# A change to a kernel

A Trainium2 kernel in raw Bass. Each change is traced through the code before it is run; then its result is given, and at the end why.

## The inputs

From the reference program:

~~~python
D_MODEL = 1024
BATCH = 1
SEQ = 256
DEPTH = 1
HEAD_DIM = 64
SWA_Q_HEADS = 8
SWA_KV_HEADS = 2
SWA_GROUP = SWA_Q_HEADS // SWA_KV_HEADS
WINDOW = 128
DIFF_HEADS = 4
DIFF_V_DIM = 2 * HEAD_DIM
SWA_WIDTH = SWA_Q_HEADS * HEAD_DIM
DIFF_WIDTH = DIFF_HEADS * DIFF_V_DIM
MIX_WIDTH = SWA_WIDTH + DIFF_WIDTH
QA_COLS = SWA_Q_HEADS * HEAD_DIM
KA_COLS = SWA_KV_HEADS * HEAD_DIM
VA_COLS = SWA_KV_HEADS * HEAD_DIM
QB_COLS = DIFF_HEADS * 2 * HEAD_DIM
KB_COLS = DIFF_HEADS * 2 * HEAD_DIM
VB_COLS = DIFF_HEADS * DIFF_V_DIM
IN_COLS = QA_COLS + KA_COLS + VA_COLS + QB_COLS + KB_COLS + VB_COLS
IN_SPLITS = (QA_COLS, QA_COLS + KA_COLS, QA_COLS + KA_COLS + VA_COLS,
             QA_COLS + KA_COLS + VA_COLS + QB_COLS,
             QA_COLS + KA_COLS + VA_COLS + QB_COLS + KB_COLS)
Q_BLOCK = 128
D_FF = 4 * D_MODEL
CONV_WIDTH = 3
EPS = 1e-6
N_HEADS_DIL = 8
N_HEADS_SB = 8
D_DIL = N_HEADS_DIL * HEAD_DIM
D_SB = N_HEADS_SB * HEAD_DIM
D_MIX = D_DIL + D_SB
def setup_inputs(seed=0):
    out = dict(first_inputs(seed))
    for name, value in second_inputs(seed + 1).items():
        if name != "x":
            out[name + "_2"] = value
    return out
def setup_inputs(seed=0):
    import zlib
    import numpy as np
    out = dict(_drawn_inputs(seed))
    spreads = {}
    factors = {'diff_lq1': 8.0,
     'conv_b': 3.266,
     'b_ada_2': 3.531,
     'g_mix_2': 8.0,
     'g_dil_out_2': 8.0,
     'g_sb_out_2': 8.0,
     'g_ffn_2': 7.718,
     'g_final_2': 2.86}
    for name, (base, spread) in spreads.items():
        noise = np.random.default_rng([zlib.crc32(name.encode()), seed]).standard_normal(out[name].shape)
        drawn = base * np.exp(spread * noise) if base else spread * noise
        out[name] = __import__('jax').numpy.asarray(drawn.astype(out[name].dtype))
    for name, factor in factors.items():
        out[name] = (out[name] * factor).astype(out[name].dtype)
    return out
~~~

## The kernel

This version passes the check below. Parts that the changes do not touch are left out, as marked.

~~~python
import math
from contextlib import ExitStack
import numpy as np
import concourse.bass as bass
from concourse import mybir
def alibi_slopes(n):
    def pow2(m):
        return [2.0 ** (-8.0 * (i + 1) / m) for i in range(m)]
    if math.log2(n).is_integer():
        return pow2(n)
    c = 2 ** int(math.floor(math.log2(n)))
    return sorted(pow2(c) + pow2(2 * c)[0::2][: n - c], reverse=True)
def two_block_kernel(nc, a, out):
# ... lines 14 to 21 left out
    P = 128
    D = a["x"].shape[2]
    S = a["x"].shape[1]
    T = S // P
    KD = D // P
    HD = 64
    HALF = 512
# ... lines 29 to 31 left out
    NEXP = a["w_gate_2"].shape[1]
    FE = a["w_gate_2"].shape[3]
    KE = FE // P
# ... lines 35 to 40 left out
    ADA_W = 1024
# ... lines 42 to 48 left out
    SWA_Q, SWA_KV, DIFF_H, DIL_H, SB_H, WINDOW = 8, 2, 4, 8, 8, 128
# ... lines 50 to 52 left out
    LANES = 3
    SLOT_N = 2 * LANES
    SLOT_W = 4096
    N_IN = 0
    IN_CHUNKS = -(-a["w_in"].shape[2] // HALF)
    N_OUT = N_IN + IN_CHUNKS
# ... lines 59 to 61 left out
    N_OUT2 = N_IN2 + IN2_CHUNKS
# ... lines 63 to 68 left out
    with ctx:
        places = {}
        def sb(name, shape, dt=f32):
# ... lines 72 to 74 left out
        def rounded_view(name, shape):
            return nc.alloc_sbuf_tensor_at(name + "_r", shape, f32r, offset=places[name])
        def sem(name):
            return ctx.enter_context(nc.semaphore(name))
        ring = sb("ring", [P, SLOT_N, SLOT_W])
        x = sb("x_tok", [P, T, D])
        hn = sb("hn", [P, T, D])
        hT = sb("hT", [P, KD, S])
        mix = sb("mix", [P, T, D])
        scratch = sb("scratch", [P, 7168])
        kT = sb("kT", [P, 8, S])
        vt = sb("v_tok", [P, T, D])
        bias = sb("bias", [P, 12, S])
        post_attn = sb("post_attn", [P, D])
        post_ffn = sb("post_ffn", [P, D])
        final_g = sb("final_g", [P, D])
        vec = sb("vec", [P, 3, P])
        ident = sb("ident", [P, P])
        from_here = sb("from_here", [P, P])
        before = sb("before", [P, P])
# ... lines 95 to 109 left out
        ms = cell(10)
# ... lines 111 to 119 stand in the diff
        nm = cell(2 * T, 8)
# ... lines 121 to 133 left out
        subc = cell(1)
# ... lines 135 to 139 left out
        PT = scratch[:, 6144:7168].rearrange("p (r n) -> p r n", r=2)
        ada = scratch[:, 0:ADA]
        halves_of_kT = kT[:, :, :].rearrange("p (b k) s -> p b (k s)", b=2)
# ... lines 143 to 151 stand in the diff
        junk = final_g[:, :]
        rows2 = kT[:, :, :].rearrange("p (t k) s -> p t (k s)", t=T)
# ... lines 154 to 171 left out
        el, el2, first = (piece(T, NEXP) for _ in range(3))
# ... lines 173 to 201 left out
        PS = [ctx.enter_context(nc.psum_tensor(f"bank{i}", [P, HALF], f32)) for i in range(8)]
        R_C, R_PRE, R_FPRE, R_MIX, R_FFN, R_SWA, R_DIL, R_SB, R_SUB = 0, 8, 16, 24, 32, 40, 44, 48, 52
# ... lines 204 to 223 left out
        s_wlo = sem("s_wlo")
# ... lines 225 to 238 stand in the diff
        s_sc = [sem("s_sc1"), sem("s_sc2")]
        s_log = [sem("s_log1"), sem("s_log2")]
# ... lines 241 to 251 left out
        s_proj = [sem("s_proj1"), sem("s_proj2")]
        s_half = sem("s_half")
        s_xsum = sem("s_xsum")
        s_sq = [sem("s_sq1"), sem("s_sq2"), sem("s_sq3")]
# ... lines 256 to 264 left out
        s_rfree = sem("s_rfree")
# ... lines 266 to 316 left out
        def split_view(lane, n=HALF):
            return [ring_r[:, place, :].rearrange("p (k n) -> p k n", n=n) for place in (LANES + lane, lane)]
        def split_part(n, part):
            lane = n % LANES
            def view(tensor, place):
                if n == N_IN + IN_CHUNKS - 1:
                    tiles = tensor[:, place, :].rearrange("p (k n) -> p k n", n=HALF)
                    return tiles[:, part * KD // 2:(part + 1) * KD // 2, 0:S]
                return tensor[:, place, part * SLOT_W // 2:(part + 1) * SLOT_W // 2]
            return view(ring, lane), view(ring_r, LANES + lane), view(ring_r, lane)
        QB0 = SWA_Q * HD + 2 * SWA_KV * HD
# ... lines 328 to 338 stand in the diff
            items2 += [(3 * part, "q", ("pair", j * P, 8 * mine + 2 * j)) for j in range(4)]
            items2 += [(3 * part + 1, "k", (j * P, 4 * mine + j)) for j in range(4)]
            items2 += [(3 * part + 2, "vt", (t, HALF * mine)) for t in range(T)]
        ITEMS = [items1, items2]
        AHEAD = [6, 10]
        def item_bank(blk, n):
# ... lines 345 to 354 stand in the diff
            if n < N_OUT:
                return s_gemm[0], 1 + max(m for m, it in enumerate(items1) if it[0] <= n - N_IN)
# ... lines 357 to 384 left out
        UNITS = [units1, units2]
# ... lines 386 to 390 left out
        def out_bank(u):
            return PS[(6 if u["kind"] == "dil" else 4) + u["t"]]
# ... lines 393 to 399 stand in the diff
        def finishes(blk):
# ... lines 401 to 404 left out
        def taken(blk, kind, where, bank):
# ... lines 406 to 412 left out
            if kind == "v":
                _, cw, c0 = where
# ... lines 415 to 420 stand in the diff
            w_in = a["w_in"].rearrange("o (k p) n -> p (o k) n", p=P)
# ... lines 422 to 429 left out
            def load(slot, src, free):
                if free is not None:
                    sp.wait_ge(*free)
                dst = ring[:, slot, :].rearrange("p (k n) -> p k n", k=src.shape[1])
                if src.shape[2] < dst.shape[2]:
                    dst = dst[:, :, 0:src.shape[2]]
                sp.dma_start(dst, src).then_inc(loaded[slot], 16)
            def straight(n, src):
                load(n % LANES, src, consumed(n - LANES) if n >= LANES else None)
            xr = a["x"].rearrange("o (t p) d -> p (o t) d", p=P)
            for t in range(T):
                sp.dma_start(x[:, t, :], xr[:, t, :]).then_inc(s_x[t], 16)
            raw = chunk_view(0)
# ... lines 443 to 452 stand in the diff
            for c in range(2):
# ... lines 454 to 475 left out
            def extra_load(m):
                src = (w_gate[:, 2, :, :], w_gate[:, 3, :, :], w_eup[:, 2, :, :])[m]
                for n, (k0, place) in enumerate(EXTRA[m]):
                    k1 = EXTRA[m][n + 1][0] if n + 1 < len(EXTRA[m]) else KD
                    sp.dma_start(place[:, 0:k1 - k0, :], src[:, k0:k1, :]).then_inc(s_extra[m], 16)
            def extra_down(e):
                for n, (k0, place) in enumerate(EXTRA_DOWN[e]):
# ... lines 483 to 489 stand in the diff
            sp.wait_ge(s_proj[1], 2 * T)
            sp.wait_ge(s_mixed, 1)
            extra_load(1)
            sp.wait_ge(s_back, 4)
# ... lines 494 to 498 left out
            sp.wait_ge(s_eg, 2)
# ... lines 500 to 529 left out
        def _(pool):
            step = [0]
            norms = [0]
            def inverse_roots(count):
                for _ in range(count):
                    first, w = ROOTS[norms[0]]
                    norms[0] += 1
                    pool.wait_ge(s_ms, norms[0])
                    pool.tensor_tensor(rstd[:, first:first + w], ms[:, first:first + w], minus_half[:, 0:w],
                                       ALU.pow).then_inc(s_rs, 1)
            def then(ins):
                step[0] += 1
                ins.then_inc(s_pool, 1)
                pool.wait_ge(s_pool, step[0])
# ... lines 544 to 569 left out
            pool.affine_select(out=bias[:, 0:SWA_Q, :], in_=bias[:, 0:SWA_Q, :], compare_op=ALU.is_ge, fill=NEG,
                               base=WINDOW - 1 - P, pattern=[[0, SWA_Q], [1, S]],
# ... lines 572 to 581 stand in the diff
                    pool.wait_ge(s_sum, 2 * (ADA_EACH * r + c) + 2)
# ... lines 583 to 590 left out
            pool.memset(tiny, 0.0).then_inc(s_bias2, 1)
# ... lines 592 to 598 stand in the diff
            pool.dma_start(wr[:, :, NGRP:NGRP + NEXP], a["w_expert_2"].rearrange("o (k p) n -> p (o k) n", p=P),
# ... lines 600 to 604 left out
# ... lines 605 to 614 stand in the diff
                pe.wait_ge(s_wlo, n + 1 + more)
            def product(dst, lhs, rhs, start, stop, **flags):
                pe.matmul(dst, lhs[0], rhs[0], start=start, stop=False, **flags)
# ... lines 618 to 624 stand in the diff
                pe.wait_ge(s_evA[blk], (n + 1) // 2)
                pe.wait_ge(s_evV[blk], n // 2)
            def project(blk, n_base, n):
                items = ITEMS[blk]
                c, kind, where = items[n]
                tag = ("attn1", "attn2")[blk]
                split_ready(n_base + c)
                bank = item_bank(blk, n)
# ... lines 633 to 636 left out
                for k in range(KD):
                    if n == 0:
                        pe.wait_ge(s_hT[tag], k + 1)
# ... lines 640 to 652 left out
            def attention(blk, n_base, fill):
# ... lines 654 to 666 left out
                for i in range(len(units) + 2):
# ... lines 668 to 682 left out
                    if i >= 2:
# ... lines 684 to 694 left out
# ... lines 695 to 712 stand in the diff
            pe.transpose(PS[7][:, 0:P], stage[:, 0, :], ident[:, :])
            pe.transpose(PS[7][:, P:2 * P], stage[:, 1, :], ident[:, :])
            pe.transpose(PS[7][:, 2 * P:2 * P + 53], stage[0:53, 2, :], ident[0:53, 0:53]).then_inc(s_vecT, 1)
            turn("attn1", hn, range(T - 1, T))
            pe.wait_ge(s_vec, 1)
            def project_first(count):
                w = split_view(N_IN % LANES)
                for half in range(2):
                    pe.wait_ge(*((s_wlo_first, 1), (s_wlo, N_IN + 1))[half])
                    for n in range(count):
                        c, kind, where = items1[n]
                        assert c == 0 and kind == "q" and n < AHEAD[0]
                        for k in range(half * KD // 2, (half + 1) * KD // 2):
                            if n == 0:
                                pe.wait_ge(s_hT["attn1"], k + 1)
                            last = product(item_bank(0, n)[:, 0:S], both(w, k, where[1], P), tiles("attn1", k),
                                           start=(k == 0), stop=(k == KD - 1))
# ... lines 730 to 732 left out
# ... lines 733 to 741 stand in the diff
            def up(i, n, more=0):
                for part in range(2):
                    split_ready(n + part, more)
                    w = split_view((n + part) % LANES)
                    for b in range(2):
                        if not isinstance(i, int):
                            pe.wait_ge(s_conv, 4 * (i - 1) + 2 * part + b + 1)
                        for f in range(2):
                            c = (2 * b + f) * P
                            for k in range(KD):
                                if isinstance(i, int) and part == b == f == 0:
                                    pe.wait_ge(s_hT["ffn"], max(k + 1, 2))
                                last = product(PS[2 * part + b][:, f * S:(f + 1) * S], both(w, k, c, P),
                                               tiles("ffn", k), start=(k == 0), stop=(k == KD - 1))
# ... lines 756 to 810 left out
            for i in range(SB_H + 2):
# ... lines 812 to 830 left out
# ... lines 831 to 838 stand in the diff
                for half, done in enumerate((s_hT["moe"], s_hTA)):
# ... lines 840 to 978 left out
        def _(sc):
            order = [0]
            def then(ins):
                order[0] += 1
                ins.then_inc(s_alink, 1)
                sc.wait_ge(s_alink, order[0])
# ... lines 985 to 989 left out
            for name, row in (("c_2", R_C), ("attn_pre_g", R_PRE), ("ffn_pre_g", R_FPRE), ("g_mix_2", R_MIX),
# ... lines 991 to 993 left out
# ... lines 994 to 1006 stand in the diff
                    split_one(n, part, more)
            def split_one(n, part, more=0):
                if n == N_IN and part == 0:
                    sc.wait_ge(s_first, 16)
                elif n == N_IN or part == 0:
                    sc.wait_ge(loaded[n % LANES], 16 * (n // LANES + 1) + 16 * more)
                raw, hi, _ = split_part(n, part)
                sc.activation(hi, raw, ACT.Copy).then_inc(s_whi, 1)
            def take(blk, pieces):
                for n in pieces:
                    if n % 2:
                        continue
                    c, kind, where = ITEMS[blk][n]
                    sc.wait_ge(s_gemm[blk], n + 1)
                    if n == 0:
                        sc.wait_ge(s_qzero, blk + 1)
                    for dst, src in taken(blk, kind, where, item_bank(blk, n)):
                        last = sc.activation(dst, src, ACT.Copy)
                    last.then_inc(s_evA[blk], 1)
            def softmaxes(blk, fill, splits):
# ... lines 1027 to 1053 left out
                for i in range(len(units) + 1):
# ... lines 1055 to 1062 left out
                        exponentials(i + 1)
# ... lines 1064 to 1069 stand in the diff
            def squares(m, t, bank_done, cleared=None, zero=None):
                if t > 0:
# ... lines 1072 to 1078 stand in the diff
            split_one(N_IN, 0)
            sc.wait_ge(s_vec, 1)
# ... lines 1081 to 1094 stand in the diff
                squares(0, t, s_proj[0], ada[:, t * (ADA // 2):(t + 1) * (ADA // 2)], zero)
            rounded("ffn", lambda k: vec[:, 2, R_FPRE + k:R_FPRE + k + 1])
            split(seq_gate(0) + 1)
            sc.activation(siluc, vec[:, 2, R_C:R_C + KD], ACT.Silu).then_inc(s_c, 1)
# ... lines 1099 to 1155 left out
            def logarithms(n):
# ... lines 1157 to 1162 left out
                sc.activation(dst, dst, ACT.Ln, bias=1.0).then_inc(s_sb1, 1)
            logarithms(0)
            for i in range(SB_H + 1):
# ... lines 1166 to 1171 left out
                take(1, BETWEEN[1].get(i, []))
# ... lines 1173 to 1179 stand in the diff
                sc.wait_ge(s_back, n + 1)
                rows = slice(n % 2 * HALF // KD, (n % 2 + 1) * HALF // KD)
                dst = hn[:, n // 2, :].rearrange("q (k p) -> q k p", k=KD)[:, :, rows]
                sc.activation(dst, PS[n][:, :].rearrange("q (p k) -> q k p", k=KD), ACT.Copy).then_inc(s_h2, 1)
# ... lines 1184 to 1223 left out
        def _(ve):
            order = [0]
            def then(ins):
                order[0] += 1
                ins.then_inc(s_link, 1)
                ve.wait_ge(s_link, order[0])
            asked, answered = [0], [0]
            def column():
                return ROOTS[asked[0]][0]
            def ask_root(ins):
                asked[0] += 1
                ins.then_inc(s_ms, 1)
            def root():
                answered[0] += 1
                ve.wait_ge(s_rs, answered[0])
                first = ROOTS[answered[0] - 1][0]
                return rstd[:, first:first + 1]
            def mean_squares(src, junk, at):
                return ve.tensor_tensor_reduce(junk, src, src, 1.0 / src.shape[1], EPS, ALU.mult, ALU.add,
                                               ms[:, at:at + 1])
            def norm(tag, t, dst):
                ask_root(mean_squares(x[:, t, :], mix[:, t, :], column()))
# ... lines 1246 to 1274 stand in the diff
                    split_one(n, part, more)
# ... lines 1276 to 1283 left out
            def take(blk, pieces):
                for n in pieces:
                    if n % 2 == 0:
                        continue
                    c, kind, where = ITEMS[blk][n]
                    ve.wait_ge(s_gemm[blk], n + 1)
                    if n == 1:
                        ve.wait_ge(s_qzero, blk + 1)
                    for dst, src in taken(blk, kind, where, item_bank(blk, n)):
                        last = ve.tensor_copy(dst, src)
                    last.then_inc(s_evV[blk], 1)
            def heads(v, t):
                return v[:, t, HALF:D].rearrange("p (h d) -> p h d", d=P)
            def softmaxes(blk, fill, splits):
# ... lines 1298 to 1343 left out
                def finish(n):
                    u = units[n]
                    r, t = row_of(u), u["t"]
                    done = list(ends.values()).index(n) + 1
# ... lines 1348 to 1357 stand in the diff
                        then(ve.tensor_tensor(den[:, r, :], den[:, r, :], esink[:, t, :], ALU.add))
                    then(ve.reciprocal(rden[:, r, :], den[:, r, :]))
                    ve.tensor_tensor(window.rearrange("p (h d) -> p h d", d=HD),
                                     out_bank(u)[:, :].rearrange("p (h d) -> p h d", d=HD),
# ... lines 1362 to 1376 stand in the diff
                        difference(i - 1)
                    if i + 1 < len(units):
# ... lines 1379 to 1384 stand in the diff
                        else:
                            finish(i - 3)
                    if i == len(units) + 1:
# ... lines 1388 to 1391 left out
                        finish(len(units) - 1)
# ... lines 1393 to 1399 stand in the diff
                    ve.wait_ge(s_sq[m], 2 * t + c + 1)
# ... lines 1401 to 1418 stand in the diff
                then(last)
                at = column()
                ask_root(ve.scalar_tensor_tensor(ms[:, at:at + 1], sq[:, 2 * t:2 * t + 1], EPS,
                                                 sq[:, 2 * t + 1:2 * t + 2], ALU.add, ALU.add))
                return root()
# ... lines 1424 to 1451 left out
            for t in range(T):
                ve.tensor_scalar(hn[:, t, :], x[:, t, :], root(), None, ALU.mult).then_inc(s_src["attn1"], 1)
# ... lines 1454 to 1456 left out
            ve.tensor_scalar(subc, vec[:, 2, R_SUB:R_SUB + 1], 1.0 - LAMBDA_INIT, None, ALU.mult).then_inc(s_vec, 1)
# ... lines 1458 to 1466 left out
            ve.wait_ge(s_sink, 16)
# ... lines 1468 to 1483 stand in the diff
                last = ve.scalar_tensor_tensor(bias[:, h, :], negdist[:, :], float(np.float32(dil_slopes[h])),
                                               lncount[:, :], ALU.mult, ALU.add)
# ... lines 1486 to 1493 stand in the diff
            split(seq_gate(0) + 1)
# ... lines 1495 to 1551 left out
            ve.wait_ge(s_mod, 1)
# ... lines 1553 to 1559 stand in the diff
            ve.scalar_tensor_tensor(gffnc, modc[:, 3, :], 1.0, vec[:, 2, R_FFN:R_FFN + KD], ALU.add, ALU.mult)\
# ... lines 1561 to 1575 left out
            for i in range(SB_H + 1):
# ... lines 1577 to 1590 left out
                if i >= 1:
                    n = i - 1
                    ve.wait_ge(s_R, n + 1)
                    dst = PT[:, n % 2, 0:384]
                    ve.tensor_tensor(dst, PS[2 + n % 2][:, 0:384], dst, ALU.add).then_inc(s_t, 1)
                take(1, BETWEEN[1].get(i, []))
                if i - 1 in SPLITS[1]:
                    split_one(*SPLITS[1][i - 1])
# ... lines 1599 to 1612 stand in the diff
# ... lines 1613 to 1759 left out
~~~

## The check

Each version is built for the chip and then run in the instruction-level simulator with its race detector on. The run must end, and the outputs must be finite and agree with the reference within bounds. A version can fail by a data race, a semaphore race, a deadlock, NaN or inf, wrong values, a read of memory that it has not written, or a refusal by the build. The simulator fills memory that was never written with NaN and refuses most reads of bytes that still belong to an earlier tile.

## Change 1, to the kernel above

~~~diff
--- before.py
+++ after.py
@@ -111,9 +111,11 @@
         rstd = cell(10)
         minus_half = cell(10)
         ROOTS = [(t, 1) for t in range(T)]
-        ROOTS += [(5 * t, 5) for t in range(T)]
+        ROOTS += [(5 * t, 1) for t in range(T)]
+        ROOTS += [(5 * t + 1, 4) for t in range(T)]
         ROOTS += [(0, 1), (1, 1)] * (2 * T)
-        ROOTS += [(2 * t, 2) for t in range(T)]
+        ROOTS += [(2 * t + 1, 1) for t in range(T)]
+        ROOTS += [(2 * t, 1) for t in range(T)]
         ROOTS += [(t, 1) for t in range(T)] * 2
         tiny = cell(1)
         sq = cell(4)
@@ -143,9 +145,10 @@
         ada_buf = [halves_of_kT[:, 0, :], halves_of_kT[:, 1, :], scratch[:, ADA:ADA + ADA_W], final_g[:, :]]
         conv = mix[:, :, :].rearrange("p c (f s) -> p c f s", s=S)
         hi_T = rounded_view("hT", [P, KD, S])
-        lo_T = {"attn1": rounded_view("hn", [P, KD, S]), "mix1": rounded_view("kT", [P, KD, S]),
-                "ffn": rounded_view("v_tok", [P, KD, S]), "mix2": rounded_view("bias", [P, KD, S])}
-        lo_T["attn2"] = lo_T["attn1"]
+        lo_T = {"attn1": rounded_view("hn", [P, KD, S]), "ffn": rounded_view("v_tok", [P, KD, S]),
+                "sb": rounded_view("bias", [P, 12, S])}
+        lo_T["swa"] = lo_T["diff"] = lo_T["attn2"] = lo_T["attn1"]
+        lo_T["dil"] = lo_T["sb"]
         act_r = lo_T["attn1"][:, :, :].rearrange("p (c f) s -> p c f s", c=2)
         ring_r = rounded_view("ring", [P, SLOT_N, SLOT_W])
         shifted = hn[:, :, :].rearrange("p t (k s) -> p (t k) s", s=S)
@@ -225,14 +228,34 @@
         s_first = sem("s_first")
         s_wlo_first = sem("s_wlo_first")
         s_adaz = sem("s_adaz")
-        s_hhi = {t: sem("s_hhi_" + t) for t in ("attn1", "mix1", "ffn", "attn2", "mix2")}
         s_shift = sem("s_shift")
         s_prod = sem("s_prod")
         s_ahi = sem("s_ahi")
-        TURNS = ["attn1", "mix1", "ffn", "attn2", "mix2", "moe"]
-        s_src = {t: sem("s_src_" + t) for t in TURNS}
-        s_turn = {t: sem("s_turn_" + t) for t in TURNS}
-        s_hT = {t: sem("s_hT_" + t) for t in TURNS}
+        HALF_K = KD // 2
+        TURN_K = {"attn1": (0, KD), "swa": (0, HALF_K), "diff": (HALF_K, KD), "ffn": (0, KD), "attn2": (0, KD),
+                  "sb": (HALF_K, KD), "dil": (0, HALF_K), "moe": (0, KD)}
+        TURN_BANKS = {"attn1": (0, 1, 2, 3), "swa": (6, 7), "diff": (2, 3), "ffn": (2, 3, 4, 5),
+                      "attn2": (0, 1, 2, 3), "sb": (4, 5), "dil": (2, 3), "moe": (2, 3, 6, 7)}
+        PROJ_BANKS = [{(0, 0): 6, (1, 0): 7, (0, 1): 0, (1, 1): 1}, {(0, 0): 4, (1, 0): 5, (0, 1): 0, (1, 1): 1}]
+        DOWN_BANKS = {(t, c): 4 + 2 * t + c for t in range(T) for c in range(2)}
+        GROUP = {t: {"swa": "mix1", "diff": "mix1", "sb": "mix2", "dil": "mix2"}.get(t, t) for t in TURN_K}
+        SECOND = ("diff", "dil")
+        TURNS = list(dict.fromkeys(GROUP.values()))
+        per_turn = lambda name: {t: named[GROUP[t]] for named in [{g: sem(name + g) for g in TURNS}] for t in TURN_K}
+        s_hhi = per_turn("s_hhi_")
+        def turned_tile(tag, k):
+            j = k - TURN_K[tag][0]
+            return PS[TURN_BANKS[tag][j // 2]][:, (j % 2) * S:(j % 2 + 1) * S]
+        def place_in_turn(tag, k):
+            return k - TURN_K[tag][0] + (HALF_K if tag in SECOND else 0)
+        def turn_count(tag, k):
+            return place_in_turn(tag, k) // 2 + 1
+        def low_tile(tag, k, n0=0, n=S):
+            row = k + HALF_K if tag == "sb" else k
+            return lo_T[tag][:, row, n0:n0 + n]
+        s_src = per_turn("s_src_")
+        s_turn = per_turn("s_turn_")
+        s_hT = per_turn("s_hT_")
         s_gemm = [sem("s_gemm1"), sem("s_gemm2")]
         s_evA = [sem("s_evA1"), sem("s_evA2")]
         s_evV = [sem("s_evV1"), sem("s_evV2")]
@@ -328,11 +351,11 @@
         KB0 = QB0 + DIFF_H * P
         items1 = [(0, "q", ("pair", j * P, 2 * j)) for j in range(4)]
         items1 += [(1, "ka", (0, 0)), (1, "v", (P, P, 0))]
-        for pair_of in range(2):
-            for h in (2 * pair_of, 2 * pair_of + 1):
-                items1.append(((QB0 + h * P) // HALF, "q", ("pair", (QB0 + h * P) % HALF, 8 + 2 * h)))
-                items1.append(((KB0 + h * P) // HALF, "k", ((KB0 + h * P) % HALF, 1 + h)))
-            items1.append((3 + pair_of, "v", (S * (1 - pair_of), S, P + S * pair_of)))
+        q_item = lambda h: ((QB0 + h * P) // HALF, "q", ("pair", (QB0 + h * P) % HALF, 8 + 2 * h))
+        k_item = lambda h: ((KB0 + h * P) // HALF, "k", ((KB0 + h * P) % HALF, 1 + h))
+        v_item = lambda pair_of: (3 + pair_of, "v", (S * (1 - pair_of), S, P + S * pair_of))
+        items1 += [q_item(0), k_item(0), q_item(1), k_item(1), q_item(2), q_item(3), v_item(0), k_item(2), k_item(3),
+                   v_item(1)]
         items2 = []
         for part in range(2):
             mine = 1 - part
@@ -345,10 +368,13 @@
             return PS[(4 + n) % 8] if n < AHEAD[blk] else PS[6 + n % 2]
         def item_waits(blk, n):
             return n - 8 if n < AHEAD[blk] else n - 2 if n >= AHEAD[blk] + 2 else None
+        FIRST_HALF = [("swa", {9: None, 10: (0, 0), 11: (1, 0), 12: (0, 1), 13: (1, 1)}),
+                      ("sb", {2: None, 4: (0, 0), 5: (1, 0), 6: (0, 1), 7: (1, 1)})]
+        PARTS_AT = [(9, 10), (2, 3)]
         BETWEEN = [{0: [6], 1: [7], 2: [8], 3: [9], 4: [10], 5: [11], 6: [12], 7: [13, 14], 8: [15]},
                    {0: [10, 11], 1: [12], 2: [13], 3: [14], 4: [15, 16], 5: [17], 6: [18], 7: [19]}]
-        SPLITS = [{1: (N_IN + 3, 0), 2: (N_IN + 3, 1), 4: (N_IN + 4, 0), 5: (N_IN + 4, 1), 8: (N_OUT, 0),
-                   9: (N_OUT, 1)},
+        SPLITS = [{1: (N_IN + 3, 0), 2: (N_IN + 3, 1), 4: (N_IN + 4, 0), 5: (N_IN + 4, 1), 7: (N_OUT, 0),
+                   8: (N_OUT, 1), 9: (N_OUT + 1, 0), 10: (N_OUT + 1, 1)},
                   {0: (N_IN2 + 4, 0), 1: (N_IN2 + 4, 1), 2: (N_IN2 + 5, 0), 3: (N_IN2 + 5, 1), 5: (N_OUT2, 0),
                    6: (N_OUT2, 1), 7: (N_OUT2 + 1, 0), 8: (N_OUT2 + 1, 1)}]
         def consumed(n):
@@ -393,7 +419,9 @@
         def needs(blk, i, values=False):
             if blk == 1:
                 return len(items2)
-            return AHEAD[0] + (5 * ((i - 3) // 3) - (0 if values else 1) if i >= 6 else 0)
+            if i < 6:
+                return AHEAD[0]
+            return (13 if values else 10) if i < 9 else (16 if values else 15)
         def turned(u):
             maps = u["maps"][0::2] if u["kind"] == "diff" else u["maps"]
             return [(i * u["w"] + kb * P, kb, m) for i, m in enumerate(maps) for kb in range(u["t"] + 1)]
@@ -415,6 +443,8 @@
                 return [(vt[:, :, c0:c0 + cw], bank[:, 0:T * cw].rearrange("p (t n) -> p t n", t=T))]
             t, c0 = where
             return [(vt[:, t, c0:c0 + HALF], bank[:, :])]
+        gain_of_mix = [lambda k: vec[:, 2, R_SWA + k:R_SWA + k + 1] if k < HALF_K else subc,
+                       lambda k: vec[:, 2, R_DIL + k:R_DIL + k + 1]]
         block = ctx.enter_context(nc.Block())
         @block.sync
         def _(sp):
@@ -443,10 +473,12 @@
             for half, done in enumerate((s_first, loaded[0])):
                 tiles_of_half = slice(half * KD // 2, (half + 1) * KD // 2)
                 sp.dma_start(raw[:, tiles_of_half, :], w_in[:, tiles_of_half, 0:HALF]).then_inc(done, 16)
+            for c in range(1, LANES):
+                straight(N_IN + c, w_in[:, :, c * HALF:(c + 1) * HALF])
             sp.dma_start(sinks, a["swa_sinks"][0].partition_broadcast(P)).then_inc(s_sink, 16)
             for n, name in enumerate(("diff_lq1", "diff_lk1", "diff_lq2", "diff_lk2")):
                 sp.dma_start(lamv[:, n, :], a[name][0].partition_broadcast(P)).then_inc(s_lamv, 16)
-            for c in range(1, IN_CHUNKS):
+            for c in range(LANES, IN_CHUNKS):
                 straight(N_IN + c, w_in[:, :, c * HALF:min((c + 1) * HALF, w_in.shape[2])])
             for c in range(2):
                 straight(N_OUT + c, w_out[:, :, c * HALF:(c + 1) * HALF])
@@ -483,7 +515,7 @@
                     k1 = EXTRA_DOWN[e][n + 1][0] if n + 1 < len(EXTRA_DOWN[e]) else KE
                     sp.dma_start(place[:, 0:k1 - k0, :], w_edown[:, 4 + e, k0:k1, :]).then_inc(s_extra[e], 16)
             expert_load(0, 0, 0, consumed(N_MOE - LANES))
-            sp.wait_ge(s_src["mix2"], T)
+            sp.wait_ge(s_src["dil"], 2 * T)
             extra_load(0)
             for c in (1, 2):
                 expert_load(0, 0, c, consumed(N_MOE - LANES + c))
@@ -572,10 +604,10 @@
                                channel_multiplier=-1).then_inc(s_mask, 1)
             pool.dma_start(post_attn[:, :], a["attn_post_g"][0].partition_broadcast(P)).then_inc(s_rows, 16)
             pool.dma_start(post_ffn[:, :], a["ffn_post_g"][0].partition_broadcast(P)).then_inc(s_rows, 16)
-            inverse_roots(3 * T)
+            inverse_roots(4 * T)
             pool.wait_ge(s_adaz, 2)
             pool.dma_start(ada[0:1, :], a["b_ada_2"]).then_inc(s_ada0, 16)
-            pool.wait_ge(s_sq[0], 2 * T)
+            pool.wait_ge(s_turn["ffn"], KD // 2)
             w_ada = a["w_ada_2"].rearrange("o (k p) n -> p (o k) n", p=P)
             with pool.Fori(0, ADA // ADA_W) as r:
                 for c in range(ADA_EACH):
@@ -592,7 +624,7 @@
             inverse_roots(2 * T)
             pool.wait_ge(s_adam, 6)
             pool.memset(qz[:, :, :], 0.0).then_inc(s_qzero, 1)
-            inverse_roots(T)
+            inverse_roots(2 * T)
             pool.wait_ge(s_mixed, 1)
             pool.dma_start(wr[:, :, 0:NGRP], a["w_group_2"].rearrange("o (k p) n -> p (o k) n", p=P),
                            allow_slow_non_contiguous=True).then_inc(s_wr, 16)
@@ -605,10 +637,10 @@
         def _(pe):
             def turn(tag, src, tiles_of_tokens=range(T)):
                 for t in tiles_of_tokens:
-                    pe.wait_ge(s_src[tag], t + 1)
-                    for k in range(KD):
-                        c = (k % 2) * S + t * P
-                        last = pe.transpose(PS[k // 2][:, c:c + P], src[:, t, k * P:(k + 1) * P], ident[:, :])
+                    pe.wait_ge(s_src[tag], t + 1 + (T if tag in SECOND else 0))
+                    for k in range(*TURN_K[tag]):
+                        last = pe.transpose(turned_tile(tag, k)[:, t * P:(t + 1) * P], src[:, t, k * P:(k + 1) * P],
+                                            ident[:, :])
                         if k % 2 and t == T - 1:
                             last.then_inc(s_turn[tag], 1)
             def split_ready(n, more=0):
@@ -618,7 +650,7 @@
                 pe.matmul(dst, lhs[0], rhs[1], start=False, stop=False, **flags)
                 return pe.matmul(dst, lhs[1], rhs[0], start=False, stop=stop, **flags)
             def tiles(tag, k, n0=0, n=S):
-                return [hi_T[:, k, n0:n0 + n], lo_T[tag][:, k, n0:n0 + n]]
+                return [hi_T[:, k, n0:n0 + n], low_tile(tag, k, n0, n)]
             def both(w, k, c0, n):
                 return [v[:, k, c0:c0 + n] for v in w]
             def piece_taken(blk, n):
@@ -695,18 +727,31 @@
                         last.then_inc(s_pv[blk], 1)
                     for n in fill.get(i, []):
                         project(blk, n_base, n)
-            def out_projection(blk, n_base):
-                tag = ("mix1", "mix2")[blk]
+                    tag, steps = FIRST_HALF[blk]
+                    if i in steps and steps[i] is None:
+                        if blk == 0:
+                            piece_taken(blk, len(items1))
+                        turn(tag, mix)
+                    elif i in steps:
+                        t, c = steps[i]
+                        if PROJ_BANKS[blk][t, c] < 2:
+                            pe.wait_ge(s_log[blk], len(units) - 1 + PROJ_BANKS[blk][t, c])
+                        out_projection(blk, tag, t, c, first=True)
+            def out_projection(blk, tag, t, c, first):
+                n = (N_OUT, N_OUT2)[blk] + c
+                split_ready(n)
+                w = split_view(n % LANES)
+                ks = range(*TURN_K[tag])
+                for j, k in enumerate(ks):
+                    pe.wait_ge(s_hT[tag], max(place_in_turn(tag, k) + 1, 2))
+                    last = product(PS[PROJ_BANKS[blk][t, c]][:, :], tiles(tag, k, t * P, P), both(w, k, 0, HALF),
+                                   start=(first and j == 0), stop=(not first and k == ks[-1]), skip_group_check=True)
+                return last
+            def rest_of_projection(blk, tag):
+                turn(tag, mix)
                 for t in range(T):
                     for c in range(2):
-                        split_ready(n_base + c)
-                        w = split_view((n_base + c) % LANES)
-                        for k in range(KD):
-                            if t == 0 and c == 0:
-                                pe.wait_ge(s_hT[tag], k + 1)
-                            last = product(PS[4 + 2 * t + c][:, :], tiles(tag, k, t * P, P), both(w, k, 0, HALF),
-                                           start=(k == 0), stop=(k == KD - 1))
-                        last.then_inc(s_proj[blk], 1)
+                        out_projection(blk, tag, t, c, first=False).then_inc(s_proj[blk], 1)
             pe.wait_ge(s_const, 1)
             turn("attn1", hn, range(T - 1))
             pe.wait_ge(s_stage, 16 * 12)
@@ -733,9 +778,8 @@
             for n in range(4, AHEAD[0]):
                 project(0, N_IN, n)
             attention(0, N_IN, BETWEEN[0])
-            turn("mix1", mix)
-            out_projection(0, N_OUT)
-            turn("ffn", hn)
+            rest_of_projection(0, "diff")
+            turn("ffn", rows2)
             def zero_sums():
                 for b in range(4, 8):
                     pe.matmul(PS[b][:, :], zrow[:, 0:P], zrow[:, :], start=True, stop=False, skip_group_check=True)
@@ -831,8 +875,7 @@
                 for n in BETWEEN[1].get(i, []):
                     project(1, N_IN2, n)
             attention(1, N_IN2, {})
-            turn("mix2", mix)
-            out_projection(1, N_OUT2)
+            rest_of_projection(1, "dil")
             turn("moe", hn)
             pe.wait_ge(s_wr, 32)
             for n in range(KD // 2):
@@ -994,13 +1037,13 @@
                 sc.dma_start(stage[row:row + v.shape[0], 2, :], v).then_inc(s_stage, 16)
             def scaled(tag, scale, shift=None):
                 for k in (2, 3, 6, 7):
-                    sc.wait_ge(s_turn[tag], k // 2 + 1)
-                    sc.activation(hT[:, k, :], PS[k // 2][:, (k % 2) * S:(k % 2 + 1) * S], ACT.Identity,
+                    sc.wait_ge(s_turn[tag], turn_count(tag, k))
+                    sc.activation(hT[:, k, :], turned_tile(tag, k), ACT.Identity,
                                   scale=scale(k), bias=0.0 if shift is None else shift(k)).then_inc(s_hTA, 1)
             def rounded(tag, scale, shift=None):
-                for k in range(KD):
-                    sc.wait_ge(s_turn[tag], k // 2 + 1)
-                    sc.activation(hi_T[:, k, :], PS[k // 2][:, (k % 2) * S:(k % 2 + 1) * S], ACT.Identity,
+                for k in range(*TURN_K[tag]):
+                    sc.wait_ge(s_turn[tag], turn_count(tag, k))
+                    sc.activation(hi_T[:, k, :], turned_tile(tag, k), ACT.Identity,
                                   scale=scale(k), bias=0.0 if shift is None else shift(k)).then_inc(s_hhi[tag], 1)
             def split(n, more=0):
                 for part in range(2):
@@ -1064,6 +1107,8 @@
                     take(blk, fill.get(i, []))
                     if i in splits:
                         split_one(*splits[i])
+                    if i == PARTS_AT[blk][0]:
+                        rounded(("swa", "sb")[blk], gain_of_mix[blk])
                     for t in range(T):
                         if blk == 0 and i == min(ends[("diff", t)] + 3, len(units)):
                             head_squares(t)
@@ -1072,7 +1117,8 @@
                     sc.wait_ge(s_sq[m], 2 * t)
                 for c in range(2):
                     sc.wait_ge(bank_done, 2 * t + c + 1)
-                    sc.activation(junk[:, c * HALF:(c + 1) * HALF], PS[4 + 2 * t + c][:, :], ACT.Square,
+                    bank = (PROJ_BANKS[0], DOWN_BANKS)[m][t, c]
+                    sc.activation(junk[:, c * HALF:(c + 1) * HALF], PS[bank][:, :], ACT.Square,
                                   scale=D ** -0.5, accum_out=sq[:, 2 * t + c:2 * t + c + 1]).then_inc(s_sq[m], 1)
                     if c == 0 and cleared is not None:
                         sc.activation(cleared, zero, ACT.Copy, scale=0.0).then_inc(s_adaz, 1)
@@ -1081,14 +1127,12 @@
             rounded("attn1", lambda k: vec[:, 2, R_PRE + k:R_PRE + k + 1])
             split_one(N_IN, 1)
             split(N_IN + 1)
+            split(N_IN + 2)
             sc.wait_ge(s_lamx, 1)
             sc.activation(lam2, lam2, ACT.Exp).then_inc(s_lame, 1)
-            take(0, range(3))
-            split(N_IN + 2)
-            take(0, range(3, AHEAD[0]))
+            take(0, range(AHEAD[0]))
             softmaxes(0, BETWEEN[0], SPLITS[0])
-            split(N_OUT + 1)
-            rounded("mix1", lambda k: vec[:, 2, R_SWA + k:R_SWA + k + 1] if k < 4 else subc)
+            rounded("diff", gain_of_mix[0])
             split(N_FFN)
             zero = ident[:, P - 1:P].broadcast_to([P, ADA // 2])
             for t in range(T):
@@ -1173,7 +1217,7 @@
                 if i in SPLITS[1]:
                     split_one(*SPLITS[1][i])
             softmaxes(1, {}, {})
-            rounded("mix2", lambda k: vec[:, 2, R_DIL + k:R_DIL + k + 1])
+            rounded("dil", gain_of_mix[1])
             sc.wait_ge(s_modc, 2)
             scaled("moe", lambda k: gffnc[:, k:k + 1], lambda k: modc[:, 2, k:k + 1])
             for n in range(4):
@@ -1246,29 +1290,28 @@
                 ve.tensor_scalar(dst[:, t, :], x[:, t, :], root(), None, ALU.mult).then_inc(s_src[tag], 1)
             def scaled(tag, scale, shift=None):
                 for k in (0, 1, 4, 5):
-                    ve.wait_ge(s_turn[tag], k // 2 + 1)
-                    src = PS[k // 2][:, (k % 2) * S:(k % 2 + 1) * S]
+                    ve.wait_ge(s_turn[tag], turn_count(tag, k))
+                    src = turned_tile(tag, k)
                     if shift is None:
                         ins = ve.tensor_scalar(hT[:, k, :], src, scale(k), None, ALU.mult)
                     else:
                         ins = ve.tensor_scalar(hT[:, k, :], src, scale(k), shift(k), ALU.mult, ALU.add)
                     ins.then_inc(s_hT[tag], 1)
             def low(tag, scale, shift=None):
-                dst = lo_T[tag]
-                for k in range(KD + 1):
-                    if k < KD:
-                        ve.wait_ge(s_hhi[tag], k // 2 * 2 + 2)
-                    if k < KD:
-                        src = PS[k // 2][:, (k % 2) * S:(k % 2 + 1) * S]
+                first, end = TURN_K[tag]
+                for k in range(first, end + 1):
+                    if k < end:
+                        ve.wait_ge(s_hhi[tag], place_in_turn(tag, k) // 2 * 2 + 2)
+                        src = turned_tile(tag, k)
                         if shift is None:
-                            ve.scalar_tensor_tensor(dst[:, k, :], src, scale(k), hi_T[:, k, :],
+                            ve.scalar_tensor_tensor(low_tile(tag, k), src, scale(k), hi_T[:, k, :],
                                                     ALU.mult, ALU.subtract).then_inc(s_hT[tag], 1)
                         else:
                             ve.tensor_scalar(shifted[:, k, :], src, scale(k), shift(k), ALU.mult, ALU.add)\
                                 .then_inc(s_shift, 1)
-                    if shift is not None and k > 0:
+                    if shift is not None and k > first:
                         ve.wait_ge(s_shift, k)
-                        ve.tensor_tensor(dst[:, k - 1, :], shifted[:, k - 1, :], hi_T[:, k - 1, :], ALU.subtract)\
+                        ve.tensor_tensor(low_tile(tag, k - 1), shifted[:, k - 1, :], hi_T[:, k - 1, :], ALU.subtract)\
                             .then_inc(s_hT[tag], 1)
             def split(n, more=0):
                 for part in range(2):
@@ -1348,10 +1391,10 @@
                     window = mix[:, t, 0:HALF]
                     ve.wait_ge(s_pv[blk], n + 1)
                     if u["kind"] == "diff":
-                        ve.tensor_scalar(window, window, root(), None, ALU.mult)
+                        root()
                         ve.tensor_tensor(heads(mix, t), out_bank(u)[:, :].rearrange("p (h d) -> p h d", d=P),
                                          rstd[:, 5 * t + 1:5 * t + 5].unsqueeze(2).broadcast_to([P, DIFF_H, P]),
-                                         ALU.mult).then_inc(s_src["mix1"], 1)
+                                         ALU.mult).then_inc(s_src["diff"], 1)
                         return
                     if u["kind"] == "swa":
                         ve.wait_ge(s_ske, t + 1)
@@ -1362,15 +1405,12 @@
                                      rden[:, r, :].unsqueeze(2).broadcast_to([P, 8, HD]), ALU.mult)\
                         .then_inc(s_done[blk], 1)
                     ve.wait_ge(s_done[blk], done)
-                    if u["kind"] == "swa":
-                        mean_squares(window, junk[:, 0:HALF], 5 * t)
-                        return
-                    ask_root(mean_squares(window, junk[:, 0:HALF], 2 * t))
-                    root()
-                    for c in range(2):
-                        last = ve.tensor_scalar(mix[:, t, c * HALF:(c + 1) * HALF], mix[:, t, c * HALF:(c + 1) * HALF],
-                                                rstd[:, 2 * t + c:2 * t + c + 1], None, ALU.mult)
-                    last.then_inc(s_src["mix2"], 1)
+                    ask_root(mean_squares(window, junk[:, 0:HALF], column()))
+                    if u["kind"] == "dil":
+                        ve.tensor_scalar(window, window, root(), None, ALU.mult).then_inc(s_src["dil"], 1)
+                def scale_window(t):
+                    window = mix[:, t, 0:HALF]
+                    ve.tensor_scalar(window, window, root(), None, ALU.mult).then_inc(s_src["swa"], 1)
                 logits(0)
                 for i in range(len(units) + 2):
                     if 1 <= i <= len(units) and units[i - 1]["kind"] == "diff":
@@ -1379,6 +1419,12 @@
                         logits(i + 1)
                     if blk == 1 and i in (0, 1):
                         stick_breaking_out(i)
+                    if blk == 1 and i in (1, 2):
+                        stick_breaking_scale(i - 1)
+                    if blk == 0 and i - 4 in (ends[("swa", t)] for t in range(T)):
+                        scale_window(units[i - 4]["t"])
+                    if i == PARTS_AT[blk][1]:
+                        low(("swa", "sb")[blk], gain_of_mix[blk])
                     if i - 3 in ends.values():
                         if units[i - 3]["kind"] == "diff":
                             ask_heads(units[i - 3]["t"])
@@ -1393,7 +1439,7 @@
                     take(blk, fill.get(i, []))
                     if i - 1 in splits:
                         split_one(*splits[i - 1])
-            def post_norm(m, rows, t, read=None):
+            def post_norm(m, banks, rows, t, read=None):
                 at = column()
                 for c in range(2):
                     half = slice(c * HALF, (c + 1) * HALF)
@@ -1401,18 +1447,18 @@
                     if c == 1:
                         ask_root(ve.scalar_tensor_tensor(ms[:, at:at + 1], sq[:, 2 * t:2 * t + 1], EPS,
                                                          sq[:, 2 * t + 1:2 * t + 2], ALU.add, ALU.add))
-                    last = ve.tensor_tensor(mix[:, t, half], PS[4 + 2 * t + c][:, :], rows[:, half], ALU.mult)
+                    last = ve.tensor_tensor(mix[:, t, half], PS[banks[t, c]][:, :], rows[:, half], ALU.mult)
                 if read is None:
                     then(last)
                 else:
                     last.then_inc(read, 1)
                     ve.wait_ge(read, 1)
                 then(ve.scalar_tensor_tensor(x[:, t, :], mix[:, t, :], root(), x[:, t, :], ALU.mult, ALU.add))
-            def gated(bank, rows, t, bank_done):
+            def gated(banks, rows, t, bank_done):
                 for c in range(2):
                     half = slice(c * HALF, (c + 1) * HALF)
                     ve.wait_ge(bank_done, 2 * t + c + 1)
-                    then(ve.tensor_tensor(mix[:, t, half], PS[bank + 2 * t + c][:, :], rows[:, half], ALU.mult))
+                    then(ve.tensor_tensor(mix[:, t, half], PS[banks[t, c]][:, :], rows[:, half], ALU.mult))
                     then(ve.tensor_tensor(x[:, t, half], x[:, t, half], mix[:, t, half], ALU.add))
                     last = ve.tensor_tensor_reduce(mix[:, t, half], x[:, t, half], x[:, t, half], 1.0 / D, 0.0,
                                                    ALU.mult, ALU.add, sq[:, 2 * t + c:2 * t + c + 1])
@@ -1468,16 +1514,14 @@
             ve.tensor_scalar(negsink, sinks, -1.0, None, ALU.mult)
             ve.wait_ge(s_lame, 1)
             then(ve.tensor_scalar(lam, lam2[:, 0:1], lam2[:, 1:2], LAMBDA_INIT, ALU.subtract, ALU.add))
-            take(0, range(3))
+            take(0, range(AHEAD[0] - 2))
             split(N_IN + 2)
-            take(0, range(3, AHEAD[0] - 1))
             ve.wait_ge(s_const, 7)
             multiplicity()
-            take(0, range(AHEAD[0] - 1, AHEAD[0]))
+            take(0, range(AHEAD[0] - 2, AHEAD[0]))
             ve.wait_ge(s_mask, 1)
             softmaxes(0, BETWEEN[0], SPLITS[0])
-            low("mix1", lambda k: vec[:, 2, R_SWA + k:R_SWA + k + 1] if k < 4 else subc)
-            split(N_OUT + 1)
+            low("diff", gain_of_mix[0])
             ve.tensor_scalar(frac, iota[:, 0:NEXP], 1.0 / 64, None, ALU.mult)
             log_of_multiplicity()
             for h in range(DIL_H):
@@ -1486,8 +1530,8 @@
             then(last)
             ve.wait_ge(s_rows, 32)
             for t in range(T):
-                post_norm(0, post_attn, t)
-                norm("ffn", t, hn)
+                post_norm(0, PROJ_BANKS[0], post_attn, t)
+                norm("ffn", t, rows2)
                 if t == 0:
                     split(N_FFN)
             low("ffn", lambda k: vec[:, 2, R_FPRE + k:R_FPRE + k + 1])
@@ -1553,7 +1597,7 @@
             ve.scalar_tensor_tensor(gmixc, modc[:, 1, :], 1.0, vec[:, 2, R_MIX:R_MIX + KD], ALU.add, ALU.mult)\
                 .then_inc(s_modc, 1)
             for t in range(T):
-                post_norm(1, post_ffn, t, read=s_rfree if t == T - 1 else None)
+                post_norm(1, DOWN_BANKS, post_ffn, t, read=s_rfree if t == T - 1 else None)
                 norm("attn2", t, rows2)
             ve.wait_ge(s_modc, 1)
             ve.wait_ge(s_mod, 6)
@@ -1599,14 +1643,17 @@
             def stick_breaking_out(t):
                 ve.wait_ge(s_sbo, SB_H)
                 then(ve.tensor_copy(mix[:, t, HALF:D], PS[4 + t][:, :]))
-                then(mean_squares(mix[:, t, HALF:D], junk[:, HALF:D], 2 * t + 1))
+                ask_root(mean_squares(mix[:, t, HALF:D], junk[:, HALF:D], column()))
+            def stick_breaking_scale(t):
+                ve.tensor_scalar(mix[:, t, HALF:D], mix[:, t, HALF:D], root(), None, ALU.mult)\
+                    .then_inc(s_src["sb"], 1)
             split_one(*SPLITS[1][SB_H])
             softmaxes(1, {}, {})
             ve.memset(ranks[:, :, PASSES * NEXP:], -1.0).then_inc(s_mixed, 1)
-            low("mix2", lambda k: vec[:, 2, R_DIL + k:R_DIL + k + 1])
+            low("dil", gain_of_mix[1])
             ve.wait_ge(s_mod, 6)
             for t in range(T):
-                r = gated(4, post_attn, t, s_proj[1])
+                r = gated(PROJ_BANKS[1], post_attn, t, s_proj[1])
                 ve.tensor_scalar(hn[:, t, :], x[:, t, :], r, None, ALU.mult).then_inc(s_src["moe"], 1)
             scaled("moe", lambda k: gffnc[:, k:k + 1], lambda k: modc[:, 2, k:k + 1])
             def over_n(v, n):
~~~

### Trace

1. The diff in order.
 - ROOTS splits (5t,5) into (5t,1) and (5t+1,4), and (2t,2) into (2t+1,1) and (2t,1).
 - lo_T: swa, diff and attn2 share hn; sb and dil share `bias`.
 - New tables TURN_K, TURN_BANKS, PROJ_BANKS and GROUP, with s_src, s_turn, s_hT and s_hhi shared per group.
 - items1, SPLITS and `needs` are reordered.
 - SP loads chunks 1 and 2 earlier, and `extra_load(0)` waits on dil.
 - Pool: 4T roots, the ada gate becomes s_turn["ffn"], and 2T mix2 roots.
 - PE: turns by half, and half of the out projection inside attention.
 - ACT and DVE: rounded/low inside `softmaxes`, and `scale_window` and `stick_breaking_scale` are added.
 - norm("ffn") writes rows2 instead of hn. post_norm, gated and squares take bank maps.

2. Root order, T=2. Is each answer the one asked? Block 1 asks swa0 (col 0) and swa1 (col 5) in `finish`, then the head roots (1..4, 6..9). The new list is 0,5,(1,4),(6,4), and `root()` is called by scale_window 0, scale_window 1, then the diff finishes. Block 2 asks sb0 (1), sb1 (3), dil0 (0), dil1 (2), matching the list. The list grows by 2T, and the two Pool calls grow by T each. The early attn1 Pool call is in left-out lines. Order and growth agree.

3. Items and chunks. QB0=768 puts q0,q1 in chunk 1 and q2,q3 in chunk 2; KB0=1280 puts k0,k1 in chunk 2 and k2,k3 in chunk 3; v0 is in chunk 3 and v1 in chunk 4. The list is 6 q0, 7 k0, 8 q1, 9 k1, 10 q2, 11 q3, 12 v0, 13 k2, 14 k3, 15 v1. Units 6–8 need k1 (10 items) and v0 (13); units 9–11 need k3 (15) and v1 (16). `needs` gives exactly those.
 `consumed`: chunk 5 follows chunk 2, s_gemm≥12 (item 11, PE step 5), and is split by ACT at 7. Chunk 6 follows chunk 3, ≥15 (item 14, step 7), and is split at 9. Neither split precedes its supply, and the order 3,4,5,6 keeps `s_wlo` counts valid.

4. Does step 9 of block 1 deadlock? Steps reaching 13 in range(len(units)+2) give 12 units. DVE does logits(10) at i=9 before scale_window(1), and PE at step 9 waits `s_src["swa"]` for 2 after its own scores. If PE scored only unit 9 by then, the cycle would close. The score lines (654–682) are left out. DVE's `logits(0)` before the loop and logits(i+1) inside, and items 13 and 14 packed into step 7, fit PE one unit ahead: scores(10) at step 9. On that reading DVE reaches scale_window, whose root was asked at i=8 (end 5 plus 3). ACT's `rounded` at 9 follows its exponentials and take. DVE's `low` at 10 needs only ACT's 9. The printed lines show no cycle.

5. Banks 6 and 7 for turn "swa". `piece_taken(blk, 16)` waits evA≥8 and evV≥8, so all items have left those banks; item 15 is taken at step 8. Tiles 0,1 go to bank 6 and 2,3 to bank 7. At step 10 projection (0,0) writes bank 6, first waiting s_hT≥max(1,2)=2: both tiles have been read by DVE, and by ACT before that through s_hhi≥2. By k=3 it waits 4, so bank 7 is free for (1,0). The max with 2 is the line that protects the second tile.

6. Banks 0 and 1: (0,1) waits s_log≥11 (unit 10, even bank) and (1,1) waits ≥12 (unit 11). Block 2 with six units waits 5 and 6. Both groups stay open until the second half: start is set only on the first product, the rest accumulate. The Trainium skill on PSUM says a first_mm clears the whole bank's written bits; no other start goes to 6, 7, 0 or 1 in between in block 1, since diff turns in 2,3 and PV in 4,5. In block 2 the open banks are 4,5,0,1, dil PV uses 6,7 and its turn uses 2,3. Clean.

7. Shared counters. diff waits s_src 3,4 after swa's 1,2; turn_count gives 3,4; s_hhi 6,8; s_hT 5..8. dil, with k from 0 and place from 4, gives the same. sb, with k from 4, has place 0..3. One engine increments each.

8. lo memory. swa and diff write hn rows 0–3 and 4–7 after all items1 products, carried by piece_taken before the turn. sb writes bias rows 8–11, dil rows 0–3. Dil logits read bias rows 0–7 while sb's low runs at i=3: rows 8–11 are disjoint. Does anything else occupy 8–11? The EXTRA places and `piece` are left out.

9. rows2 is kT, and so are ada_buf 0 and 1. Could w_ada land on rows2 before PE reads it? The gate is now `s_turn["ffn"]` ≥ 4: increments come at k=1,3,5,7 on t=1, so the last transpose is done. That also implies s_sq[0]≥4 by way of post_norm. The K reads in kT end before s_proj. Covered.

10. ffn turn uses banks 2–5, which hold diff tiles and PV outputs. Both are read before s_src["ffn"]. `up` writes banks 0,1 first, waiting s_hT to 8 within part 0, before banks 2,3. `zero_sums` writes 4–7; its call is left out. After `up` it is ordered, since hT has reached 8; before `up` it would overwrite tiles 4–7. The printed lines only define it ahead of `up`, so this stays the main uncertainty.

11. moe turn uses 2,3,6,7: dil tiles and dil outputs, all read before s_src["moe"]. The back transposes write PS[0..3], with banks 2,3 reached last; the earlier ones already read the `hT` tiles that came from banks 2,3, so the reads precede. `gated` reads PROJ_BANKS[1] after s_proj. post_norm and squares use matching maps.

12. Added DVE neighbours. stick_breaking_out copies under `then`, then its mean square goes through s_ms; scaling in place follows the s_rs wait. sb's turn into banks 4,5 follows s_src≥2, hence both copies. scale_window's in-place write also follows its root. The dropped `then` only separated writes of dead junk, which the `then` on the copy in `stick_breaking_out(1)` still orders; the ms value is consumed through s_ms.

13. Startup. ACT splits chunk 2 before `take`; DVE takes items 1 and 3 first, then splits chunk 2, then item 5. PE's items 4 and 5 use chunk 1, so they do not wait on chunk 2. SP's early loads need no free slot.

14. Weighing: the riskiest new access is projection (0,0) into bank 6 over the swa tiles, closed by `max(place_in_turn(tag, k) + 1, 2)`; the unseen zero_sums call and the bias rows remain as possible races. No printed line fails, so the forecast is a pass.

Verdict before the run: it passes the check (chance of passing: 71 in 100).

### Result

The version passed the check. It also gave the right result on a Trainium2 chip.

## Why change 1 passed

A near version failed with a data race:

~~~text
PsumBankConflict: PSUM bank conflict (core 0): PE WRITE(bank6) and the earlier DVE READ(bank6) both use PSUM bank 6, partitions 0-31, and nothing orders them: the earlier instruction is DVE instruction #125 and engine PE is only synchronized with DVE instructions through #124.
[cut]
~~~

From that version to this one:

~~~diff
--- before.py
+++ after.py
@@ -744,5 +744,5 @@
                 ks = range(*TURN_K[tag])
                 for j, k in enumerate(ks):
-                    pe.wait_ge(s_hT[tag], place_in_turn(tag, k) + 1)
+                    pe.wait_ge(s_hT[tag], max(place_in_turn(tag, k) + 1, 2))
                     last = product(PS[PROJ_BANKS[blk][t, c]][:, :], tiles(tag, k, t * P, P), both(w, k, 0, HALF),
                                    start=(first and j == 0), stop=(not first and k == ks[-1]), skip_group_check=True)
~~~

The tightest place is the first out projection of block 1. `TURN_BANKS` puts the "swa" tiles k=0 and k=1 side by side in bank 6, and `PROJ_BANKS[0]` gives (0, 0) bank 6 as well. `low` reads each tile from PSUM on the Vector engine and increments `s_hT[tag]` once per tile. The projection therefore overwrites a bank that two reads must leave first. `pe.wait_ge(s_hT[tag], max(place_in_turn(tag, k) + 1, 2))` makes the first product wait for both, and the ACT reads come earlier through `s_hhi`.

The near version waited `place_in_turn(tag, k) + 1`, which is 1 at k=0. Its message fits: a PE write to bank 6, a DVE read of bank 6, PE synchronized only through DVE #124 while the read is #125. The message does not name the tile, but the repair only raises the wait at place 0 from 1 to 2, and the second increment of `s_hT` comes from the k=1 read in `low`, so #125 is that read. The kernel before the change was safe with `k + 1`, because it turned in banks 0 to 3 and projected into banks 4 to 7.

The deciding rule is in the message and in the Trainium skill's PSUM page: two engines may not use one bank and quadrant unordered, whatever columns they touch. On the chip such an overlap raises `PSUM_COLLISION`; no chip run of the near version is shown.

The trace in hindsight. The forecast was right, and step 5 decided it: the wait of 2 frees bank 6 of both tiles. Step 12 is false in "sb's turn into banks 4,5 follows s_src≥2": the first transposes wait `t + 1`, which is 1. They are safe because `stick_breaking_out(1)`, whose copy is under `then`, precedes `stick_breaking_scale(0)` at i=1. Step 4 took PE's one-unit lead from left-out score lines. Step 6's claim of no other start, step 8's use of bias rows and step 10's `zero_sums` call also rested on left-out lines. The passing run leaves none of these as a failure in this version.

To carry over. When a change lets a matmul write a PSUM bank that still holds transposed tiles, count the tiles in that bank and check that the first write waits for the last read of all of them, not only for its own operand.
